# Redistributing the one-hot row construction of the gate-spreading loop across GpSimd, VectorE and ScalarE

A Trainium2 kernel in raw Bass, reviewed for correctness before it was run.

## The reference

~~~python
import math
import jax, jax.numpy as jnp
from jax import lax
import numpy as np
D_MODEL = 1024
BATCH = 1
SEQ = 256
DEPTH = 1
DEC_BATCH = 1
DEC_SEQ = 1024
PAST_LEN = 128
MIX_WIDTH = D_MODEL
ATTN_WIDTH = MIX_WIDTH // 2
FOURIER_WIDTH = MIX_WIDTH - ATTN_WIDTH
N_ATTN_HEADS = 4
ATTN_HEAD_V = ATTN_WIDTH // N_ATTN_HEADS
ATTN_HEAD_QK = ATTN_HEAD_V // 2
N_FOURIER_GROUPS = 4
FOURIER_GROUP = FOURIER_WIDTH // N_FOURIER_GROUPS
IN_PROJ_WIDTH = 3 * ATTN_WIDTH + FOURIER_WIDTH
Q_BLOCK = 128
PEER_HEADS = 8
PEER_N_KEYS = 128
PEER_N_EXPERTS = PEER_N_KEYS * PEER_N_KEYS
PEER_QUERY_DIM = 128
PEER_HALF = PEER_QUERY_DIM // 2
PEER_TOPK = 16
TOKEN_BLOCK = 128
LN_EPS = 1e-5
RMS_EPS = 1e-5
DEEPNORM_ALPHA = (2 * DEPTH) ** 0.25
DEEPNORM_BETA = (8 * DEPTH) ** -0.25
kernel_name = 'hybrid_diffattn_fnet_peer_encoder'
def layer_norm(x, g, b):
    xf = x.astype(jnp.float32)
    mu = jnp.mean(xf, axis=-1, keepdims=True)
    xc = xf - mu
    var = jnp.mean(xc * xc, axis=-1, keepdims=True)
    y = xc * lax.rsqrt(var + LN_EPS) * g.astype(jnp.float32) + b.astype(jnp.float32)
    return y.astype(x.dtype)
def alibi_slopes():
    h = jnp.arange(1, N_ATTN_HEADS + 1, dtype=jnp.float32)
    return jnp.exp2(-8.0 * h / N_ATTN_HEADS)
def lambda_init_fn(layer):
    return 0.8 - 0.6 * math.exp(-0.3 * layer)
def diff_attention(q, k, v, lam, slopes):
    B, S = q.shape[0], q.shape[1]
    nb = S // Q_BLOCK
    scale = ATTN_HEAD_QK ** -0.5
    qf = (q.astype(jnp.float32) * scale).reshape(B, nb, Q_BLOCK, N_ATTN_HEADS, 2, ATTN_HEAD_QK)
    qf = qf.transpose(1, 0, 2, 3, 4, 5)
    kf = k.astype(jnp.float32)
    kpos = jnp.arange(S, dtype=jnp.float32)
    starts = jnp.arange(nb, dtype=jnp.int32) * Q_BLOCK
    def block(args):
        qb, start = args
        s = jnp.einsum('bqhcd,bkhcd->bhcqk', qb, kf)
        qpos = (start + jnp.arange(Q_BLOCK, dtype=jnp.int32)).astype(jnp.float32)
        dist = jnp.abs(qpos[:, None] - kpos[None, :])
        s = s - (slopes[:, None, None] * dist)[None, :, None]
        p = jax.nn.softmax(s, axis=-1)
        a = p[:, :, 0] - lam * p[:, :, 1]
        return jnp.einsum('bhqk,bkhe->bqhe', a.astype(v.dtype), v)
    o = lax.map(block, (qf, starts))
    return o.transpose(1, 0, 2, 3, 4).reshape(B, S, N_ATTN_HEADS, ATTN_HEAD_V)
def head_rms_norm(o, g, out_scale):
    of = o.astype(jnp.float32)
    y = of * lax.rsqrt(jnp.mean(of * of, axis=-1, keepdims=True) + RMS_EPS) * g.astype(jnp.float32)
    return (y * out_scale).astype(o.dtype)
def fourier_mix(xf, w_f, b_f):
    z = jnp.fft.fft2(xf.astype(jnp.float32), axes=(1, 3), norm='ortho').real.astype(xf.dtype)
    return jnp.einsum('bsgc,gce->bsge', z, w_f) + b_f
def peer(x, wq, subkeys, u, v):
    B, S, D = x.shape
    xt = x.reshape(-1, TOKEN_BLOCK, D)
    def chunk(xc):
        q = (xc @ wq).reshape(TOKEN_BLOCK, PEER_HEADS, 2, PEER_HALF)
        sc = jnp.einsum('thcd,hcnd->thcn', q.astype(jnp.float32), subkeys.astype(jnp.float32))
        s_top, i_top = lax.top_k(sc, PEER_TOPK)
        cand = s_top[:, :, 0, :, None] + s_top[:, :, 1, None, :]
        cidx = i_top[:, :, 0, :, None] * PEER_N_KEYS + i_top[:, :, 1, None, :]
        cand = cand.reshape(TOKEN_BLOCK, PEER_HEADS, PEER_TOPK * PEER_TOPK)
        cidx = cidx.reshape(TOKEN_BLOCK, PEER_HEADS, PEER_TOPK * PEER_TOPK)
        best, pos = lax.top_k(cand, PEER_TOPK)
        eidx = jnp.take_along_axis(cidx, pos, axis=-1)
        g = jax.nn.softmax(best, axis=-1)
        act = jax.nn.gelu(jnp.einsum('td,thkd->thk', xc, u[eidx]).astype(jnp.float32))
        coef = (g * act).astype(xc.dtype)
        return jnp.einsum('thk,thkd->td', coef, v[eidx])
    return lax.map(chunk, xt).reshape(B, S, D)
def encoder_layer(x, layer, w_in, lq1, lk1, lq2, lk2, subln_g, w_fourier, b_fourier, w_out,
                  ln1_g, ln1_b, peer_wq, peer_subkeys, peer_u, peer_v, ln2_g, ln2_b):
    B, S, _ = x.shape
    h = x @ w_in
    q = h[..., :ATTN_WIDTH].reshape(B, S, N_ATTN_HEADS, 2, ATTN_HEAD_QK)
    k = h[..., ATTN_WIDTH:2 * ATTN_WIDTH].reshape(B, S, N_ATTN_HEADS, 2, ATTN_HEAD_QK)
    v = h[..., 2 * ATTN_WIDTH:3 * ATTN_WIDTH].reshape(B, S, N_ATTN_HEADS, ATTN_HEAD_V)
    xf = h[..., 3 * ATTN_WIDTH:].reshape(B, S, N_FOURIER_GROUPS, FOURIER_GROUP)
    linit = lambda_init_fn(layer)
    lam = (jnp.exp(jnp.sum(lq1.astype(jnp.float32) * lk1.astype(jnp.float32)))
           - jnp.exp(jnp.sum(lq2.astype(jnp.float32) * lk2.astype(jnp.float32))) + linit)
    o = diff_attention(q, k, v, lam, alibi_slopes())
    o = head_rms_norm(o, subln_g, 1.0 - linit).reshape(B, S, ATTN_WIDTH)
    f = fourier_mix(xf, w_fourier, b_fourier).reshape(B, S, FOURIER_WIDTH)
    mix = jnp.concatenate([o, f], axis=-1) @ w_out
    x = layer_norm(DEEPNORM_ALPHA * x + mix, ln1_g, ln1_b)
    x = layer_norm(DEEPNORM_ALPHA * x + peer(x, peer_wq, peer_subkeys, peer_u, peer_v), ln2_g, ln2_b)
    return x
def run_trunk(x, ln_in_g, ln_in_b, w_in, lambda_q1, lambda_k1, lambda_q2, lambda_k2, subln_g,
              w_fourier, b_fourier, w_out, ln1_g, ln1_b, peer_wq, peer_subkeys, peer_u, peer_v,
              ln2_g, ln2_b):
    x = layer_norm(x, ln_in_g, ln_in_b)
    for l in range(DEPTH):
        x = encoder_layer(x, l, w_in[l], lambda_q1[l], lambda_k1[l], lambda_q2[l], lambda_k2[l],
                          subln_g[l], w_fourier[l], b_fourier[l], w_out[l], ln1_g[l], ln1_b[l],
                          peer_wq[l], peer_subkeys[l], peer_u[l], peer_v[l], ln2_g[l], ln2_b[l])
    return x
def setup_inputs(seed: int = 0) -> dict:
    key = jax.random.key(seed)
    ks = jax.random.split(key, 24)
    f32 = jnp.float32
    def nrm(k, shape, scale):
        return jax.random.normal(k, shape, f32) * scale
    col_scale = jnp.concatenate([jnp.ones((2 * ATTN_WIDTH,), f32),
                                 jnp.full((ATTN_WIDTH + FOURIER_WIDTH,), DEEPNORM_BETA, f32)])
    return {
        'x_prompt': nrm(ks[0], (BATCH, SEQ, D_MODEL), 1.0),
        'x_sample': nrm(ks[1], (DEC_BATCH, DEC_SEQ, D_MODEL), 1.0),
        'ln_in_g': 1.0 + nrm(ks[2], (D_MODEL,), 0.02),
        'ln_in_b': nrm(ks[3], (D_MODEL,), 0.02),
        'w_in': nrm(ks[4], (DEPTH, D_MODEL, IN_PROJ_WIDTH), D_MODEL ** -0.5) * col_scale,
        'lambda_q1': nrm(ks[5], (DEPTH, ATTN_HEAD_QK), 0.1),
        'lambda_k1': nrm(ks[6], (DEPTH, ATTN_HEAD_QK), 0.1),
        'lambda_q2': nrm(ks[7], (DEPTH, ATTN_HEAD_QK), 0.1),
        'lambda_k2': nrm(ks[8], (DEPTH, ATTN_HEAD_QK), 0.1),
        'subln_g': 1.0 + nrm(ks[9], (DEPTH, ATTN_HEAD_V), 0.02),
        'w_fourier': nrm(ks[10], (DEPTH, N_FOURIER_GROUPS, FOURIER_GROUP, FOURIER_GROUP),
                         FOURIER_GROUP ** -0.5 * DEEPNORM_BETA),
        'b_fourier': nrm(ks[11], (DEPTH, N_FOURIER_GROUPS, FOURIER_GROUP), 0.02),
        'w_out': nrm(ks[12], (DEPTH, MIX_WIDTH, D_MODEL), MIX_WIDTH ** -0.5 * DEEPNORM_BETA),
        'ln1_g': 1.0 + nrm(ks[13], (DEPTH, D_MODEL), 0.02),
        'ln1_b': nrm(ks[14], (DEPTH, D_MODEL), 0.02),
        'peer_wq': nrm(ks[15], (DEPTH, D_MODEL, PEER_HEADS * PEER_QUERY_DIM), D_MODEL ** -0.5),
        'peer_subkeys': nrm(ks[16], (DEPTH, PEER_HEADS, 2, PEER_N_KEYS, PEER_HALF), PEER_HALF ** -0.5),
        'peer_u': nrm(ks[17], (DEPTH, PEER_N_EXPERTS, D_MODEL), D_MODEL ** -0.5),
        'peer_v': nrm(ks[18], (DEPTH, PEER_N_EXPERTS, D_MODEL), DEEPNORM_BETA),
        'ln2_g': 1.0 + nrm(ks[19], (DEPTH, D_MODEL), 0.02),
        'ln2_b': nrm(ks[20], (DEPTH, D_MODEL), 0.02),
    }
def reference(x_prompt, x_sample, ln_in_g, ln_in_b, w_in, lambda_q1, lambda_k1, lambda_q2,
              lambda_k2, subln_g, w_fourier, b_fourier, w_out, ln1_g, ln1_b, peer_wq,
              peer_subkeys, peer_u, peer_v, ln2_g, ln2_b):
    y_prompt = run_trunk(x_prompt, ln_in_g, ln_in_b, w_in, lambda_q1, lambda_k1, lambda_q2,
                         lambda_k2, subln_g, w_fourier, b_fourier, w_out, ln1_g, ln1_b, peer_wq,
                         peer_subkeys, peer_u, peer_v, ln2_g, ln2_b)
    y_sample = run_trunk(x_sample, ln_in_g, ln_in_b, w_in, lambda_q1, lambda_k1, lambda_q2,
                         lambda_k2, subln_g, w_fourier, b_fourier, w_out, ln1_g, ln1_b, peer_wq,
                         peer_subkeys, peer_u, peer_v, ln2_g, ln2_b)
    return (y_prompt, y_sample)
_drawn_inputs = setup_inputs
def setup_inputs(seed=0):
    import zlib
    import numpy as np
    out = dict(_drawn_inputs(seed))
    spreads = {}
    factors = {}
    for name, (base, spread) in spreads.items():
        noise = np.random.default_rng([zlib.crc32(name.encode()), seed]).standard_normal(out[name].shape)
        drawn = base * np.exp(spread * noise) if base else spread * noise
        out[name] = __import__('jax').numpy.asarray(drawn.astype(out[name].dtype))
    for name, factor in factors.items():
        out[name] = (out[name] * factor).astype(out[name].dtype)
    return out
~~~

## The kernel before

This version passed the check below.

Parts that the change does not touch are left out, as marked.

~~~python
from contextlib import ExitStack
import numpy as np
import concourse.bass as bass
from concourse import mybir
F32 = mybir.dt.float32
U32 = mybir.dt.uint32
F32R = mybir.dt.float32r
ALU = mybir.AluOpType
ACT = mybir.ActivationFunctionType
AX = mybir.AxisListType
P = 128
D = 1024
DC = D // P
S_PROMPT, S_SAMPLE = 256, 1024
NT = (S_PROMPT + S_SAMPLE) // P
T = NT * P
H = 4
HF = 4
DQK = 64
PH = 8
NK = 128
TOPK = 16
NSLOT = PH * TOPK
EPS = 1e-5
ALPHA = 2.0 ** 0.25
LAMBDA_INIT = 0.8 - 0.6
OUT_SCALE = 1.0 - LAMBDA_INIT
SLOPES = [2.0 ** (-8.0 * (h + 1) / H) for h in range(H)]
BATCHES = [(2, S_SAMPLE // P), (0, S_PROMPT // P)]
DIST_W = 2 * S_SAMPLE - P
RING = 8
NG = 4
ND = NT - NG
TD = ND * P
HN = TD // 2
NP = NK // 2
KP = NP // NG
SP_ = 2 * NSLOT // KP
GB_T = 4
NB = P // GB_T
assert KP * NG == NP and SP_ * KP == 2 * NSLOT and 2 * HN == TD and SP_ % RING == 0
NEG = -3.0e38
POOL_ORDER = "6 v0 2 v1 2 u0 3 u1 3"
DVE_ORDER = "5 g0 5 l0 a 1 g1 a 1 a l1 1 a 1 a 1 a 1"
def token_blocks():
    return [(a, min(a + 512, T)) for a in range(0, T, 512)]
def build(nc, x, ln_g, ln_b, w_in, lq1, lk1, lq2, lk2, subln_g, w_f, b_f, w_out, ln1_g, ln1_b,
          wq, skt, pu, ut, pv, ln2_g, ln2_b, dft_sample, dft_prompt, dft_chan, gates, out):
    ctx = ExitStack()
    with ctx:
        origin = (nc.sbuf_base + 31) // 32 * 32
        def sb(name, at, cols, dt=F32):
            assert origin + 4 * (at + cols) <= nc.sbuf_usable_end
            return nc.alloc_sbuf_tensor_at(name, [P, cols], dt, offset=origin + 4 * at)
        def sem(name):
            return ctx.enter_context(nc.semaphore(name))
        BIG, XLN, QK, WB, GB, SM = 0, 20480, 30720, 40960, 49152, 51200
        big = sb("big", BIG, NT * 2 * D)
        xln = sb("xln", XLN, NT * D)
        qk = sb("qk", QK, DC * T)
        wbuf = sb("wbuf", WB, 8 * D)
        gb = sb("gb", GB, 2 * D)
        ident = sb("ident", SM, P)
        idx_sb = sb("idx_sb", SM + P, (NG + 1) * P, U32)
        small = sb("small", SM + (NG + 2) * P, 1200)
        xh_sb, xl_sb = sb("xh_sb", BIG, DC * TD, F32R), sb("xl_sb", BIG + DC * TD, DC * TD, F32R)
        a_at = BIG + 2 * DC * TD
        ah_sb, al_sb = sb("ah_sb", a_at, 4 * TD, F32R), sb("al_sb", a_at + 4 * TD, 4 * TD, F32R)
        peer_at = a_at + 8 * TD
        assert peer_at + 2 * D <= XLN
# ... lines 71 to 108 left out
        gate = sm(NSLOT)
        iota_row = sm(P)
        n_mark = n_small[0]
        lam4 = sm(4 * DQK).rearrange("p (a d) -> p a d", a=4)
# ... lines 113 to 142 left out
        iu = wk(2 * PH * TOPK).bitcast(U32).rearrange("p (r k) -> p r k", r=2 * PH)
        hot = wk(16 * P).rearrange("p (w b n) -> p w b n", w=2, b=8)
        slot_t = wk(3 * P).rearrange("p (w t) -> p w t", w=3)
        idx = idx_sb[:, 0:NG * P].rearrange("p (t s) -> p t s", t=NG)
        idx_u = idx_sb[:, NG * P:]
# ... lines 148 to 166 left out
        twin = [ctx.enter_context(nc.psum_tensor(f"twin{b}", [P, 1024], F32)) for b in range(4)]
# ... lines 168 to 180 left out
        sk_in = sem("sk_in")
        const_done = sem("const_done")
        dve_chain = sem("dve_chain")
        var_done = sem("var_done")
        std_done = sem("std_done")
        ln_in_done = sem("ln_in_done")
        xt_mm, xt_ev = sem("xt_mm"), sem("xt_ev")
        qk_mm, qk_ev = sem("qk_mm"), sem("qk_ev")
        vf_mm, vf_ev = sem("vf_mm"), sem("vf_ev")
        dft_mm, dft_ev = sem("dft_mm"), sem("dft_ev")
        z_mm, z_ev = sem("z_mm"), sem("z_ev")
        f_mm, f_ev = sem("f_mm"), sem("f_ev")
        lam_dots, lam_exp = sem("lam_dots"), sem("lam_exp")
        s_mm, biased, exped, diffed = sem("s_mm"), sem("biased"), sem("exped"), sem("diffed")
        at_mm, at_ev, pv_mm, o_ev = sem("at_mm"), sem("at_ev"), sem("pv_mm"), sem("o_ev")
        ssq_done, rms_done, o_norm = sem("ssq_done"), sem("rms_done"), sem("o_norm")
        ot_mm, ot_ev = sem("ot_mm"), sem("ot_ev")
        wo_mm, wo_add = sem("wo_mm"), sem("wo_add")
        x1_done = sem("x1_done")
        x1t_mm, x1t_ev = sem("x1t_mm"), sem("x1t_ev")
        wq_mm, wq_ev = sem("wq_mm"), sem("wq_ev")
        sc_mm, sc_ev = sem("sc_mm"), sem("sc_ev")
        iota_done = sem("iota_done")
        sc_cur = sem("sc_cur")
        chain = sem("chain")
        scores_seen, slots_free = sem("scores_seen"), sem("slots_free")
        sc_used, best_sub, gate_exp = sem("sc_used"), sem("best_sub"), sem("gate_exp")
        retrieved = sem("retrieved")
        turn_mm, turn_ev = sem("turn_mm"), sem("turn_ev")
        hot_i, hot_j = sem("hot_i"), sem("hot_j")
        g_mm, g_ev = sem("g_mm"), sem("g_ev")
        g_out, g_free = sem("g_out"), sem("g_free")
        xh_mm, xh_ev, xl_ev = sem("xh_mm"), sem("xh_ev"), sem("xl_ev")
        u_in = [sem(f"u_in{e}") for e in range(2)]
        v_in = [sem(f"v_in{e}") for e in range(2)]
        g_in = sem("g_in")
        uh_done, ul_done = sem("uh_done"), sem("ul_done")
        vh_done, vl_done = sem("vh_done"), sem("vl_done")
        h_mm, hid_done = sem("h_mm"), sem("hid_done")
        gated, ah_done, al_done = sem("gated"), sem("ah_done"), sem("al_done")
        y_mm, y_add = sem("y_mm"), sem("y_add")
        started = sem("started")
        x_cur, idx_copied, y_init = sem("x_cur"), sem("idx_copied"), sem("y_init")
        acts, gacts, coefs = sem("acts"), sem("gacts"), sem("coefs")
        row_in = [sem(f"row_in{k}") for k in range(RING)]
        row_used = [sem(f"row_used{k}") for k in range(RING)]
        y_done, y_out = sem("y_done"), sem("y_out")
        block = ctx.enter_context(nc.Block())
        USES = 2 * NSLOT // RING
        def use(t, s, v):
            return t * USES + (v * NSLOT + s) // RING + 1
        @block.sync
        def _(sp):
            for t in range(NT):
                sp.dma_start(xn[:, t, :], x[t * P:(t + 1) * P, :]).then_inc(x_in[t], 16)
                if t == 1:
                    sp.dma_start(g_row, ln_g.partition_broadcast(P)).then_inc(gain_in[0], 16)
                    sp.dma_start(b_row, ln_b.partition_broadcast(P)).then_inc(gain_in[0], 16)
            w_in_v = w_in.rearrange("(c p) n -> p c n", p=P)
# ... lines 240 to 281 left out
            with sp.Fori(0, ND) as i:
                for m in range(2):
                    sp.wait_ge(g_ev, i * NB + (NB // 2 * (m + 1) + 4))
                    sp.dma_start(g_by_i[:, :, bass.ds(i * P + 64 * m, 64)], spread[m]).then_inc(g_out, 16)
                    sp.wait_ge(g_out, i * 32 + 16 * (m + 1))
# ... lines 287 to 316 left out
            sp.wait_ge(coefs, 2 * NG)
            sp.wait_ge(al_done, 2 * NP + 2)
            sp.dma_start(g_row, ln2_g.partition_broadcast(P)).then_inc(gain_in[2], 16)
            sp.dma_start(b_row, ln2_b.partition_broadcast(P)).then_inc(gain_in[2], 16)
            for t in range(NT):
                sp.wait_ge(y_done, t + 1)
                sp.dma_start(out[t * P:(t + 1) * P, :], xn[:, t, :]).then_inc(y_out, 16)
            sp.wait_ge(y_out, 16 * NT)
        @block.gpsimd
        def _(pool):
            pool.memset(ident[:, :], 0.0).then_inc(const_done, 1)
            pool.wait_ge(const_done, 1)
            pool.affine_select(out=ident[:, :], in_=ident[:, :], compare_op=ALU.not_equal, fill=1.0, base=0,
                               pattern=[[-1, P]], channel_multiplier=1).then_inc(const_done, 1)
            pool.wait_ge(dft_mm, 3 * 2 * HF)
            pool.iota(dist, pattern=[[-1, DIST_W]], base=S_SAMPLE - P, channel_multiplier=1,
                      allow_small_or_imprecise_dtypes=True).then_inc(iota_done, 1)
            pool.wait_ge(o_norm, NT)
            pool.wait_ge(ot_ev, NT)
            pool.iota(iota16, pattern=[[1, TOPK]], base=0, channel_multiplier=0,
                      allow_small_or_imprecise_dtypes=True).then_inc(iota_done, 1)
            pool.iota(iota_row, pattern=[[1, P]], base=0, channel_multiplier=0,
                      allow_small_or_imprecise_dtypes=True).then_inc(iota_done, 1)
            pool.wait_ge(iota_done, 3)
            with pool.Fori(0, ND) as i:
                pool.wait_ge(turn_ev, i + 1)
                for b in range(NB):
                    pool.wait_ge(g_mm, i * NB + b + 1)
                    pool.sem_inc(slots_free, 1)
                    for k in range(GB_T):
                        last = pool.tensor_scalar(hot[:, 1, 4 * (b % 2) + k, :], iota_row,
                                                  slot_t[:, 1, GB_T * b + k:GB_T * b + k + 1], None, ALU.is_equal)
                    last.then_inc(hot_j, 1)
            def lo_part(which, c, e):
                hi, lo, ready, done, used = ((uh_sb, ul_sb, uh_done, ul_done, h_mm),
                                             (vh_sb, vl_sb, vh_done, vl_done, y_mm))[which]
                pool.wait_ge(ready, c + 1)
                cols = slice(e * D, (e + 1) * D)
                pool.tensor_tensor(lo[:, cols], raw[:, e, :], hi[:, cols].bitcast(F32), ALU.subtract)\
                    .then_inc(done, 1)
            def tile(g, first, last):
                def copy_indices(dst, of, n):
                    pool.tensor_copy(dst, idx[:, bass.ds(of, 1), :].rearrange("p a s -> p (a s)"))\
                        .then_inc(idx_copied, 1)
                    pool.wait_ge(idx_copied, n)
                    pool.sem_inc(slots_free, 1)
                if first:
                    copy_indices(idx_u, 0, 1)
                for k in range(KP):
                    q = g * KP + k
                    s = [k * SP_]
                    def gather(n):
                        for _ in range(n):
                            v, slot = divmod(s[0], NSLOT)
                            pool.wait_ge(row_used[s[0] % RING], use(g, slot, v))
                            pool.sem_inc(slots_free, 1)
                            pool.indirect_dma_start(
                                ring[s[0] % RING], None, (pu, pv)[v],
                                bass.IndirectOffsetOnAxis(ap=(idx_u, idx_v)[v][:, slot:slot + 1], axis=0))\
                                .then_inc(row_in[s[0] % RING], 16)
                            s[0] += 1
                    if k == KP // 2 - 1:
                        copy_indices(idx_v, g, g * 2 + 2)
                    if k == KP - 1 and not last:
                        pool.wait_ge(acts, g + 1)
                        copy_indices(idx_u, g + 1, g * 2 + 3)
                    for what in POOL_ORDER.split():
# ... lines 384 to 391 left out
                    assert s[0] == (k + 1) * SP_
            pool.wait_ge(started, 1)
            for k in range(RING):
                pool.sem_inc(row_used[k], 1)
            pool.sem_inc(ul_done, 1)
            pool.sem_inc(vl_done, 2)
            for e in range(2):
                lo_part(0, e, e)
            tile(0, True, False)
            with pool.Fori(1, NG - 1) as g:
                tile(g, False, False)
            tile(NG - 1, False, True)
# ... lines 404 to 416 left out
        def _(act_e):
# ... lines 418 to 427 left out
            for m in range(8):
                for a, b in token_blocks():
                    act_e.wait_ge(qk_mm, n + 1)
                    evac(qkv[:, m, a:b], bank(n % 8)[:, 0:b - a], scale=DQK ** -0.5 if m < 4 else 1.0)\
                        .then_inc(qk_ev, 1)
                    n += 1
# ... lines 434 to 442 left out
            for n in range(3):
# ... lines 444 to 450 left out
                for g in range(HF):
# ... lines 452 to 457 left out
                    nc.scalar.activation(xt[:, 4 + g, tok:tok + w], bank(6 + m % 2)[:, 0:w], ACT.Identity,
                                         bias=bf[:, g:g + 1]).then_inc(f_ev, 1)
            u = 0
            for h in range(H):
                for t0, nt in BATCHES:
                    for qt in range(nt):
                        for c in range(2):
                            act_e.wait_ge(biased, 2 * u + c + 1)
                            keys = prob[:, c, 0:nt * P]
                            nc.scalar.activation(keys, keys, ACT.Exp, bias=nrmax[:, c:c + 1],
                                                 accum_out=psum_row[:, c:c + 1]).then_inc(exped, 1)
                        for k in range(0, nt, 4):
# ... lines 470 to 484 left out
            act_e.wait_ge(wo_mm, 2 * NT)
            for n in range(2 * NT):
                t, half = divmod(n, 2)
                act_e.wait_ge(x1t_mm, n + 1)
                evac(xt[:, 4 * half:4 * half + 4, t * P:(t + 1) * P],
                     bank(n % 8).rearrange("p (c t) -> p c t", c=4)).then_inc(x1t_ev, 1)
            n = 0
            for m in range(8):
                for a, b in token_blocks():
                    act_e.wait_ge(wq_mm, n + 1)
                    evac(qkv[:, m, a:b], bank(n % 8)[:, 0:b - a]).then_inc(wq_ev, 1)
                    n += 1
            for n in range(4 * NT):
                act_e.wait_ge(sc_mm, n + 1)
                evac(sc[:, n // 4, 512 * (n % 4):512 * (n % 4) + 512], bank(n % 8)).then_inc(sc_ev, 1)
            def load_scores(t):
                evac(scur.rearrange("p r n -> p (r n)"), sc[:, bass.ds(t, 1), :].rearrange("p a r -> p (a r)"))\
                    .then_inc(sc_cur, 1)
            def gate_exps(t):
                act_e.wait_ge(best_sub, t + 1)
                flat = best.rearrange("p h k -> p (h k)")
                nc.scalar.activation(flat, flat, ACT.Exp).then_inc(gate_exp, 1)
            act_e.wait_ge(sc_ev, 4 * NT)
            load_scores(0)
            with act_e.Fori(0, NG) as t:
                gate_exps(t)
                act_e.wait_ge(sc_used, t + 1)
                load_scores(t + 1)
            gate_exps(NG)
            def spread_tile(i, last):
                act_e.wait_ge(turn_mm, i + 1)
                act_e.wait_ge(g_mm, i * NB + 2)
                evac(slot_t, bank(0)[:, 0:3 * P].rearrange("p (w t) -> p w t", w=3)).then_inc(turn_ev, 1)
                if not last:
                    act_e.wait_ge(sc_used, i + (NG + 1))
                    load_scores(i + (NG + 1))
                for b in range(NB):
                    if b % (NB // 2) == 0:
                        act_e.wait_ge(g_free, i * 2 + b // (NB // 2) + 1)
                    act_e.wait_ge(g_mm, i * NB + b + 3)
                    t0 = GB_T * (b % (NB // 2))
                    evac(spread[b // (NB // 2)][:, :, t0:t0 + GB_T],
                         bank(4 + b % 4).rearrange("p (t j) -> p j t", t=GB_T)).then_inc(g_ev, 1)
                if not last:
                    gate_exps(i + (NG + 1))
            act_e.sem_inc(g_ev, 4)
            act_e.sem_inc(hid_done, 2)
            with act_e.Fori(0, ND - 1) as i:
                spread_tile(i, False)
            spread_tile(ND - 1, True)
            for n in range(2 * ND):
                t, half = divmod(n, 2)
                act_e.wait_ge(xh_mm, n + 1)
                evac(xh[:, 4 * half:4 * half + 4, t * P:(t + 1) * P],
                     bank(n % 8).rearrange("p (c t) -> p c t", c=4)).then_inc(xh_ev, 1)
            def hi_part(which, q, e):
                c = q * 2 + e
                if which == 0:
                    act_e.wait_ge(h_mm, c + 1)
                    act_e.wait_ge(u_in[e], q * 16 + 16)
                    evac(uh_sb[:, e * D:(e + 1) * D], raw[:, e, :]).then_inc(uh_done, 1)
                else:
                    act_e.wait_ge(y_mm, q * ND + 2 * ND)
                    act_e.wait_ge(v_in[e], q * 16 + 16)
                    evac(vh_sb[:, e * D:(e + 1) * D], raw[:, e, :]).then_inc(vh_done, 1)
            def load_x(g):
                evac(xcur, xn[:, bass.ds(g, 1), :].rearrange("p a n -> p (a n)")).then_inc(x_cur, 1)
# ... lines 552 to 591 left out
        def _(pe):
# ... lines 593 to 657 left out
            def scores(u):
                h, t0, nt, qt = units[u]
                q0, k0 = (t0 + qt) * P, t0 * P
                for c in range(2):
                    if u:
                        pe.wait_ge(biased, 2 * (u - 1) + c + 1)
                    rows = slice(c * DQK, (c + 1) * DQK)
                    for k in range(0, nt * P, 512):
                        w = min(512, nt * P - k)
                        last = nc.tensor.matmul(wide[c][:, k:k + w], qkv[rows, h, q0:q0 + P],
                                                qkv[rows, 4 + h, k0 + k:k0 + k + w], start=True, stop=True)
                    last.then_inc(s_mm, 1)
            def mix_values(u):
# ... lines 671 to 728 left out
                    if n >= 8:
                        pe.wait_ge(wq_ev, n - 7)
                    for c in range(DC):
                        last = nc.tensor.matmul(bank(n % 8)[:, 0:b - a], w8[:, m, c, :], xt[:, c, a:b],
                                                start=(c == 0), stop=(c == DC - 1))
                    last.then_inc(wq_mm, 1)
                    n += 1
            pe.wait_ge(wq_ev, 8 * len(token_blocks()))
            pe.wait_ge(sk_in, 16)
            for n in range(4 * NT):
                t, c, h4 = n // 4, (n % 4) // 2, n % 2
                if n >= 8:
                    pe.wait_ge(sc_ev, n - 7)
                rows = slice(c * DQK, (c + 1) * DQK)
                for j in range(4):
                    h = 4 * h4 + j
                    last = nc.tensor.matmul(bank(n % 8)[:, j * NK:(j + 1) * NK], qkv[rows, h, t * P:(t + 1) * P],
                                            sk[rows, h, :], start=True, stop=True)
                last.then_inc(sc_mm, 1)
            pe.wait_ge(sc_ev, 4 * NT)
            pe.sem_inc(g_mm, 2)
            pe.sem_inc(h_mm, 2)
            pe.sem_inc(y_mm, 2 * ND)
            with pe.Fori(0, ND) as i:
                pe.wait_ge(retrieved, i + (NG + 1))
                for w, m in enumerate((iab[:, 0, :], iab[:, 1, :], gate)):
                    last = nc.tensor.transpose(bank(0)[:, w * P:(w + 1) * P], m, ident[:, :])
                last.then_inc(turn_mm, 1)
                for b in range(NB):
                    pe.wait_ge(hot_i, i * NB + b + 1)
                    pe.wait_ge(hot_j, i * NB + b + 1)
                    pe.wait_ge(g_ev, i * NB + b + 1)
                    for k in range(GB_T):
                        r = 4 * (b % 2) + k
                        last = nc.tensor.matmul(bank(4 + b % 4)[:, k * P:(k + 1) * P], hot[:, 0, r, :],
                                                hot[:, 1, r, :], start=True, stop=True)
                    last.then_inc(g_mm, 1)
            pe.wait_ge(g_free, 2 * ND + 2)
            for n in range(2 * ND):
                t, half = divmod(n, 2)
                if n >= 8:
                    pe.wait_ge(xl_ev, n - 7)
                else:
                    pe.wait_ge(g_ev, ND * NB + 4)
                for c in range(4):
                    j = 4 * half + c
                    last = nc.tensor.transpose(bank(n % 8)[:, c * P:(c + 1) * P], xn[:, NG + t, j * P:(j + 1) * P],
                                               ident[:, :])
                last.then_inc(xh_mm, 1)
            pe.wait_ge(xl_ev, 2 * ND)
            def activations(q, e):
                c = q * 2 + e
                pe.wait_ge(uh_done, c + 1)
                pe.wait_ge(ul_done, c + 2)
                pe.wait_ge(hid_done, c + 1)
                for k in range(DC):
                    for lhs, rhs in ((uh, xh), (uh, xl), (ul, xh)):
                        for h in range(2):
                            last = nc.tensor.matmul(
# ... lines 788 to 818 left out
        def _(dve):
# ... lines 820 to 828 left out
            def ln_apply(which, ready):
                nc.vector.tensor_scalar(veps, mv[:, :, 1], EPS, None, ALU.add).then_inc(var_done, 1)
                dve.wait_ge(std_done, which + 1)
                link(nc.vector.reciprocal(rstd, std))
                dve.wait_ge(gain_in[which], 32)
                for t in range(NT):
                    r = xn[:, t, :]
                    link(nc.vector.tensor_scalar(r, r, mv[:, t, 0:1], rstd[:, t:t + 1], ALU.subtract, ALU.mult))
                    link(nc.vector.tensor_tensor(r, r, g_row, ALU.mult))
                    nc.vector.tensor_tensor(r, r, b_row, ALU.add).then_inc(ready, 1)
            for t in range(NT):
# ... lines 840 to 843 left out
            for a in range(2):
                link(nc.vector.tensor_tensor_reduce(lam4[:, 2 * a, :], lam4[:, 2 * a, :], lam4[:, 2 * a + 1, :],
                                                    1.0, 0.0, ALU.mult, ALU.add, lam2[:, a:a + 1]))
            nc.vector.tensor_scalar(lam2, lam2, 0.0, None, ALU.add).then_inc(lam_dots, 1)
            dve.wait_ge(lam_exp, 1)
            link(nc.vector.tensor_scalar(nlam, elam[:, 1:2], elam[:, 0:1], -LAMBDA_INIT, ALU.subtract, ALU.add))
            link(nc.vector.tensor_scalar(sub_g, sub_g, OUT_SCALE, None, ALU.mult))
            dve.wait_ge(iota_done, 1)
            link(nc.vector.tensor_scalar(bias_h, dist, -1.0, None, ALU.mult))
            link(nc.vector.tensor_tensor(dist, dist, bias_h, ALU.max))
            u = 0
# ... lines 855 to 859 left out
            for u, (h, t0, nt, qt) in enumerate(units):
                if u % NT == 0:
                    link(nc.vector.tensor_scalar(bias_h, dist, -SLOPES[h], None, ALU.mult))
                w = nt * P
                first = S_SAMPLE - P - qt * P
                for c in range(2):
                    dve.wait_ge(s_mm, 2 * u + c + 1)
                    link(nc.vector.tensor_tensor_reduce(prob[:, c, 0:w], wide[c][:, 0:w], bias_h[:, first:first + w],
                                                        1.0, -3.0e38, ALU.add, ALU.max, rmax[:, c:c + 1]))
                    nc.vector.tensor_scalar(nrmax[:, c:c + 1], rmax[:, c:c + 1], -1.0, None, ALU.mult)\
                        .then_inc(biased, 1)
                if u >= 1:
# ... lines 872 to 874 left out
                link(nc.vector.reciprocal(rinv, psum_row))
                link(nc.vector.tensor_scalar(rinv[:, 1:2], rinv[:, 1:2], nlam, None, ALU.mult))
                if u:
                    dve.wait_ge(at_mm, att_groups(u, 0))
                link(nc.vector.tensor_scalar(diff[:, 0:w], prob[:, 0, 0:w], rinv[:, 0:1], None, ALU.mult))
                nc.vector.scalar_tensor_tensor(out=diff[:, 0:w], in0=prob[:, 1, 0:w], scalar=rinv[:, 1:2],
                                               in1=diff[:, 0:w], op0=ALU.mult, op1=ALU.add).then_inc(diffed, 1)
                dve.wait_ge(diffed, u + 1)
            hh, tt0, _, qq = units[-1]
            take_output(len(units) - 1, hh, tt0 + qq)
            dve.wait_ge(o_ev, len(units))
            for t in range(NT):
                for h in range(H):
                    o = vf[:, t, 512 + h * P:512 + (h + 1) * P]
                    last = nc.vector.tensor_tensor_reduce(scratch, o, o, 1.0 / P, EPS, ALU.mult, ALU.add,
                                                          ssq[:, t * H + h:t * H + h + 1])
                    link(last)
            nc.vector.tensor_scalar(ssq, ssq, 0.0, None, ALU.add).then_inc(ssq_done, 1)
            dve.wait_ge(rms_done, 1)
            link(nc.vector.reciprocal(rrms, rms))
            for t in range(NT):
                for h in range(H):
                    o = vf[:, t, 512 + h * P:512 + (h + 1) * P]
                    last = nc.vector.scalar_tensor_tensor(out=o, in0=o, scalar=rrms[:, t * H + h:t * H + h + 1],
                                                          in1=sub_g, op0=ALU.mult, op1=ALU.mult)
                    if h < H - 1:
                        link(last)
                last.then_inc(o_norm, 1)
            for n in range(2 * NT):
# ... lines 904 to 906 left out
                nc.vector.scalar_tensor_tensor(out=r, in0=r, scalar=ALPHA, in1=bank(n % 8),
                                               op0=ALU.mult, op1=ALU.add).then_inc(wo_add, 1)
                dve.wait_ge(wo_add, n + 1)
                if half:
# ... lines 911 to 926 left out
            def retrieval(t, gathers):
# ... lines 928 to 930 left out
                def top8(k, two):
# ... lines 932 to 937 left out
                    if k == 0:
                        for v, _, row in two:
                            behind(nc.vector.match_replace(row, v[:, 0:8], row, NEG))
                def rows(r, k):
                    if r == 0 and k == 0:
                        begin()
# ... lines 944 to 955 left out
                def positions():
                    dve.wait_ge(chain, steps[0])
                    flat = posu.rearrange("p h k -> p (h k)")
                    step(nc.vector.tensor_scalar(pshift, flat, 4, None, ALU.logical_shift_right))
                    step(nc.vector.tensor_copy(pabf[:, 0, :], pshift))
                    step(nc.vector.tensor_scalar(pshift, flat, TOPK - 1, None, ALU.bitwise_and))
                    step(nc.vector.tensor_copy(pabf[:, 1, :], pshift))
                def lookup(c, part):
                    p3 = pick.rearrange("p (s a) -> p s a", a=TOPK)
                    if part == 0:
                        step(nc.vector.tensor_tensor(
                            p3, pabf[:, c, :].unsqueeze(2).broadcast_to([P, NSLOT, TOPK]),
                            iota16.unsqueeze(1).broadcast_to([P, NSLOT, TOPK]), ALU.is_equal))
                    elif part == 1:
                        shape = [P, PH, TOPK, TOPK]
                        p4 = pick.rearrange("p (h k a) -> p h k a", h=PH, k=TOPK)
                        rows = idf.rearrange("p (r k) -> p r k", r=2 * PH)[:, c * PH:(c + 1) * PH, :]
                        step(nc.vector.tensor_tensor(p4, p4, rows.unsqueeze(2).broadcast_to(shape), ALU.mult))
                    else:
                        step(nc.vector.tensor_reduce(iab[:, c, :], p3, AX.X, ALU.add))
                def indices():
                    if gathers:
                        step(nc.vector.scalar_tensor_tensor(out=eidf, in0=iab[:, 0, :], scalar=float(NK),
                                                            in1=iab[:, 1, :], op0=ALU.mult, op1=ALU.add))
                        step(nc.vector.tensor_copy(idx[:, bass.ds(t, 1), :].rearrange("p a s -> p (a s)"), eidf))
                def gates_a():
                    step(nc.vector.tensor_copy(mx8, best[:, :, 0]))
                    nc.vector.tensor_tensor(best, best, mx8.unsqueeze(2).broadcast_to([P, PH, TOPK]),
                                            ALU.subtract).then_inc(best_sub, 1)
                def gates_b():
                    dve.wait_ge(gate_exp, t + 1)
                    step(nc.vector.tensor_reduce(gsum, best, AX.X, ALU.add))
                    step(nc.vector.reciprocal(gsum, gsum))
                    dst = gates_g[:, bass.ds(t, 1), :].rearrange("p a s -> p (a s)") if gathers else gate
                    nc.vector.tensor_tensor(dst.rearrange("p (h k) -> p h k", h=PH), best,
                                            gsum.unsqueeze(2).broadcast_to([P, PH, TOPK]), ALU.mult)\
                        .then_inc(retrieved, 1)
                out_p = [lambda r=r, k=k: rows(r, k) for r in range(0, 2 * PH, 2) for k in range(2)] + [sums]
                out_p += [lambda h=h, k=k: heads(h, k) for h in range(0, PH, 2) for k in range(2)] + [positions]
                out_p += [lambda c=c, k=k: lookup(c, k) for c in range(2) for k in range(3)]
                return out_p + [indices, gates_a, gates_b]
            dve.wait_ge(iota_done, 3)
            with dve.Fori(0, NG) as t:
                for piece in retrieval(t, True):
                    piece()
                restart()
            for piece in retrieval(NG, False):
                piece()
            restart()
            def hot_rows(i, b):
                dve.wait_ge(g_mm, i * NB + b + 1)
                for k in range(GB_T):
                    t = GB_T * b + k
                    last = nc.vector.tensor_scalar(hot[:, 0, 4 * (b % 2) + k, :], iota_row, slot_t[:, 0, t:t + 1],
                                                   slot_t[:, 2, t:t + 1], ALU.is_equal, ALU.mult)
                last.then_inc(hot_i, 1)
            with dve.Fori(0, ND - 1) as i:
                dve.wait_ge(turn_ev, i + 1)
                pieces = retrieval(i + (NG + 1), False)
                for k in range(max(NB, len(pieces))):
                    if k < len(pieces):
                        pieces[k]()
                    if k < NB:
                        hot_rows(i, k)
                restart()
            dve.wait_ge(turn_ev, ND)
            for b in range(NB):
                hot_rows(ND - 1, b)
            for n in range(2 * ND):
                t, half = divmod(n, 2)
                cols = slice(t * P, (t + 1) * P)
                rows = slice(4 * half, 4 * half + 4)
                dve.wait_ge(xh_ev, n + 1)
                nc.vector.tensor_tensor(xl[:, rows, cols], bank(n % 8).rearrange("p (c t) -> p c t", c=4),
                                        xh[:, rows, cols].bitcast(F32), ALU.subtract).then_inc(xl_ev, 1)
            dve.wait_ge(xl_ev, 2 * ND)
            for t in range(ND):
                nc.vector.tensor_scalar(xn[:, NG + t, :], xn[:, NG + t, :], ALPHA, None, ALU.mult)\
                    .then_inc(y_add, 1)
            dve.sem_inc(gated, 1)
            dve.sem_inc(al_done, 2)
            dve.sem_inc(started, 1)
            def tile(g, first, last):
                y = xn[:, bass.ds(g, 1), :].rearrange("p a n -> p (a n)")
                def slot(s):
                    k, (v, c) = s % RING, divmod(s, NSLOT)
                    dve.wait_ge(row_in[k], use(g, c, v) * 16)
                    if v == 0:
                        nc.vector.tensor_tensor_reduce(ring[k], ring[k], xcur, 1.0, 0.0, ALU.mult, ALU.add,
                                                       act[:, c:c + 1]).then_inc(row_used[k], 1)
                    else:
                        if c:
                            dve.wait_ge(row_used[(c - 1) % RING], use(g, c - 1, 1) + 1)
                        nc.vector.scalar_tensor_tensor(out=y, in0=ring[k], scalar=coef[:, c:c + 1], in1=y,
                                                       op0=ALU.mult, op1=ALU.add).then_inc(row_used[k], 1)
                def coefficients():
                    for k in range(RING):
# ... lines 1053 to 1055 left out
                    nc.vector.tensor_tensor(coef, gact, gates_g[:, bass.ds(g, 1), :].rearrange("p a s -> p (a s)"),
                                            ALU.mult).then_inc(coefs, 1)
                    nc.vector.tensor_scalar(y, xcur, ALPHA, None, ALU.mult).then_inc(coefs, 1)
                    dve.wait_ge(coefs, g * 2 + 2)
                def gated_part(q, e):
                    dve.wait_ge(hid_done, q * 2 + e + 3)
                    dve.wait_ge(g_in, q * 32 + 16 * (e + 1))
                    nc.vector.tensor_tensor(hid, hid, g_in_sb, ALU.mult).then_inc(gated, 1)
                def lo_part(q, par, e):
                    dve.wait_ge(ah_done, q * 2 + e + 1)
# ... lines 1066 to 1105 left out
            ln_apply(2, y_done)
def dft_tables(n, scale):
    a = 2.0 * np.pi * ((np.arange(n)[:, None] * np.arange(n)[None, :]) % n) / n
    return np.cos(a) * scale, np.sin(a) * scale
def kernel(**inputs):
    import numpy as _np
# ... lines 1112 to 1131 left out
    for name, a in arrays.items():
        feed[f"in_{name}"] = _np.ascontiguousarray(a)
        args.append(nc.dram_tensor(f"in_{name}", a.shape, F32, kind="ExternalInput").ap())
    args.append(nc.dram_tensor("spread_gates", (NK, P, TD), F32, kind="Internal").ap())
    args.append(nc.dram_tensor("out_y", (T, D), F32, kind="ExternalOutput").ap())
    build(nc, *args)
    r = _run(nc, [feed], core_ids=[0])
    y = r.results[0]["out_y"]
    return y[None, :S_PROMPT], y[None, S_PROMPT:]
~~~

## The change

The gate-spreading loop builds two one-hot matrices per token, and the change rebalances who builds them. GpSimd now makes three of the four gate-weighted rows of each block and VectorE only the fourth, which frees VectorE for the interleaved retrieval. ScalarE makes the unweighted rows as Relu(1 - |j - n|): four Abs activations followed by one in-place Relu over the block. It runs one block ahead of its own PSUM evacuation so that the matmuls stay fed.

~~~diff
--- before.py
+++ after.py
@@ -37,8 +37,9 @@
 KP = NP // NG
 SP_ = 2 * NSLOT // KP
 GB_T = 4
 NB = P // GB_T
+HOT_G = 3
 assert KP * NG == NP and SP_ * KP == 2 * NSLOT and 2 * HN == TD and SP_ % RING == 0
 NEG = -3.0e38
 POOL_ORDER = "6 v0 2 v1 2 u0 3 u1 3"
 DVE_ORDER = "5 g0 5 l0 a 1 g1 a 1 a l1 1 a 1 a 1 a 1"
@@ -206,9 +207,10 @@
         scores_seen, slots_free = sem("scores_seen"), sem("slots_free")
         sc_used, best_sub, gate_exp = sem("sc_used"), sem("best_sub"), sem("gate_exp")
         retrieved = sem("retrieved")
         turn_mm, turn_ev = sem("turn_mm"), sem("turn_ev")
-        hot_i, hot_j = sem("hot_i"), sem("hot_j")
+        hot_g, hot_v, hot_j = sem("hot_g"), sem("hot_v"), sem("hot_j")
+        hot_dist = sem("hot_dist")
         g_mm, g_ev = sem("g_mm"), sem("g_ev")
         g_out, g_free = sem("g_out"), sem("g_free")
         xh_mm, xh_ev, xl_ev = sem("xh_mm"), sem("xh_ev"), sem("xl_ev")
         u_in = [sem(f"u_in{e}") for e in range(2)]
@@ -342,12 +344,13 @@
                 pool.wait_ge(turn_ev, i + 1)
                 for b in range(NB):
                     pool.wait_ge(g_mm, i * NB + b + 1)
                     pool.sem_inc(slots_free, 1)
-                    for k in range(GB_T):
-                        last = pool.tensor_scalar(hot[:, 1, 4 * (b % 2) + k, :], iota_row,
-                                                  slot_t[:, 1, GB_T * b + k:GB_T * b + k + 1], None, ALU.is_equal)
-                    last.then_inc(hot_j, 1)
+                    for k in range(HOT_G):
+                        t = GB_T * b + k
+                        last = pool.tensor_scalar(hot[:, 0, 4 * (b % 2) + k, :], iota_row, slot_t[:, 0, t:t + 1],
+                                                  slot_t[:, 2, t:t + 1], ALU.is_equal, ALU.mult)
+                    last.then_inc(hot_g, 1)
             def lo_part(which, c, e):
                 hi, lo, ready, done, used = ((uh_sb, ul_sb, uh_done, ul_done, h_mm),
                                              (vh_sb, vl_sb, vh_done, vl_done, y_mm))[which]
                 pool.wait_ge(ready, c + 1)
@@ -510,16 +513,30 @@
                 gate_exps(t)
                 act_e.wait_ge(sc_used, t + 1)
                 load_scores(t + 1)
             gate_exps(NG)
+            def hot_j_rows(i, b):
+                act_e.wait_ge(g_mm, i * NB + b + 1)
+                for k in range(GB_T):
+                    t = GB_T * b + k
+                    last = nc.scalar.activation(hot[:, 1, 4 * (b % 2) + k, :], iota_row, ACT.Abs,
+                                                bias=slot_t[:, 1, t:t + 1], scale=-1.0)
+                last.then_inc(hot_dist, 1)
+                act_e.wait_ge(hot_dist, i * NB + b + 1)
+                rows = hot[:, 1, 4 * (b % 2):4 * (b % 2) + GB_T, :]
+                nc.scalar.activation(rows, rows, ACT.Relu, bias=iota_row[:, 1:2], scale=-1.0).then_inc(hot_j, 1)
             def spread_tile(i, last):
                 act_e.wait_ge(turn_mm, i + 1)
                 act_e.wait_ge(g_mm, i * NB + 2)
                 evac(slot_t, bank(0)[:, 0:3 * P].rearrange("p (w t) -> p w t", w=3)).then_inc(turn_ev, 1)
+                act_e.wait_ge(turn_ev, i + 1)
                 if not last:
                     act_e.wait_ge(sc_used, i + (NG + 1))
                     load_scores(i + (NG + 1))
+                hot_j_rows(i, 0)
                 for b in range(NB):
+                    if b + 1 < NB:
+                        hot_j_rows(i, b + 1)
                     if b % (NB // 2) == 0:
                         act_e.wait_ge(g_free, i * 2 + b // (NB // 2) + 1)
                     act_e.wait_ge(g_mm, i * NB + b + 3)
                     t0 = GB_T * (b % (NB // 2))
@@ -754,9 +771,10 @@
                 for w, m in enumerate((iab[:, 0, :], iab[:, 1, :], gate)):
                     last = nc.tensor.transpose(bank(0)[:, w * P:(w + 1) * P], m, ident[:, :])
                 last.then_inc(turn_mm, 1)
                 for b in range(NB):
-                    pe.wait_ge(hot_i, i * NB + b + 1)
+                    pe.wait_ge(hot_g, i * NB + b + 1)
+                    pe.wait_ge(hot_v, i * NB + b + 1)
                     pe.wait_ge(hot_j, i * NB + b + 1)
                     pe.wait_ge(g_ev, i * NB + b + 1)
                     for k in range(GB_T):
                         r = 4 * (b % 2) + k
@@ -1003,13 +1021,13 @@
                 piece()
             restart()
             def hot_rows(i, b):
                 dve.wait_ge(g_mm, i * NB + b + 1)
-                for k in range(GB_T):
+                for k in range(HOT_G, GB_T):
                     t = GB_T * b + k
                     last = nc.vector.tensor_scalar(hot[:, 0, 4 * (b % 2) + k, :], iota_row, slot_t[:, 0, t:t + 1],
                                                    slot_t[:, 2, t:t + 1], ALU.is_equal, ALU.mult)
-                last.then_inc(hot_i, 1)
+                last.then_inc(hot_v, 1)
             with dve.Fori(0, ND - 1) as i:
                 dve.wait_ge(turn_ev, i + 1)
                 pieces = retrieval(i + (NG + 1), False)
                 for k in range(max(NB, len(pieces))):
~~~

## The check

The check is the build for the chip, then a run in the instruction-level simulator with its race detector on. The run must end, and the outputs must be finite and agree with the reference within bounds. The ways it can end:

A. it passes
B. a data race: two accesses to the same memory (SBUF, PSUM or DRAM) that nothing orders, a PSUM bank conflict among them
C. a semaphore race: a wait that different increments can meet, or an increment or clear that is not ordered with a wait and can change what the wait sees
D. deadlock or hang: instructions wait on each other for ever, whether the build finds the cycle, the simulator stops, or the run times out
E. NaN or inf turns up in an output or on the way
F. wrong values: finite, but they differ from the reference by more than the check allows
G. a read of memory that was never written or still holds another tile's data, or an access out of bounds
H. the build refuses the kernel: no space, an operand or instruction that the hardware rules do not allow, or a check of the builder such as low-precision accumulation
I. the chip stops the program with an error

## The review, before the run

Constants: NB = 32, ND = 6, NG = 4. `g_mm` starts at 2 and `g_ev` at 4, by `sem_inc`.

**Reuse of `hot`.** Block b uses half b%2, last read by block b-2. All three writers wait for `g_mm >= i*NB+b+1`. With the initial 2, that means i*32+b-1 finished blocks, so block b-2 is done. The first block of a new tile waits for 32i+1, which covers block 30 of the previous tile. In `hot[:, 0]`, GpSimd writes k = 0..2 and VectorE writes k = 3, into disjoint rows. ScalarE alone writes `hot[:, 1]`.

**Producer to matmul.** PE waits for `hot_g`, `hot_v` and `hot_j`, each at i*NB+b+1. Each has one incrementing engine and one increment per block, 192 in all. The increment sits on the last instruction of each group, as in the earlier version. No visible use of `hot_i` remains.

**ScalarE on its own results.** `slot_t` is written by `evac(slot_t, ...)` and read as a bias by the Abs instructions. The new `act_e.wait_ge(turn_ev, i + 1)` orders these. Abs to Relu is ordered by `hot_dist`, incremented once per block by the fourth Abs and awaited at i*NB+b+1. Relu in place uses identical input and output patterns, as `gate_exps` already does.

**Overwriting `slot_t` and bank 0.** ScalarE rewrites `slot_t` only after `g_mm >= i*NB+2`, meaning every block of the previous tiles has finished. Each block followed all three one-hot signals, so GpSimd's reads of columns 0 and 2, VectorE's reads and ScalarE's bias reads are over. PE's next transposes into `bank(0)` follow blocks whose producers waited for `turn_ev`, so the old evacuation is finished.

**`iota_row` on ScalarE.** There is no direct wait on `iota_done`. However, ScalarE has waited for `sc_used`, which VectorE raises in `retrieval`, after `dve.wait_ge(iota_done, 3)`. The edge is transitive. The tile is allocated before `n_mark`, outside the part of `small` that later code may reuse.

**Deadlock.** ScalarE issues rows 0 and 1, then waits for `g_mm >= 32i+3` (block 0). PE needs only rows 0 and `g_ev >= 32i+1`, already covered by the four credits. In steady state, rows b+1 wait for block b-1, whose completion the preceding evacuation already required. Evacuation b then needs block b, whose rows were issued a step earlier. `load_scores` still precedes these rows, so VectorE's retrieval can start.

VectorE has 35 pieces. The 32 hot-row calls end at k = 31, before `gates_a` at 33 and `gates_b` at 34. ScalarE's late `gate_exps` therefore closes no cycle. The last tile uses Python integers with the same formulas.

**PSUM spread banks.** `bank(4 + b % 4)` keeps its `g_ev` and `g_mm` waits. The `g_free` protection of `spread` is unchanged.

**Numerics.** Abs computes |slot - n| with scale -1. Relu computes 1 - that, with bias `iota_row[:, 1:2]`, which holds 1.0 on every partition because the iota has base 0, step 1 and channel multiplier 0. Integer distances give exactly 1 at zero and 0 elsewhere. The gate multiplies only the `hot[:, 0]` side, so the product is unchanged. The Trainium skill's page "ScalarE: Activation LUTs" lists abs and relu as fillers in every table set, so an active Exp set serves them.

**Operands.** All are fp32 in SBUF, and the bias is [128, 1]. GpSimd's two pointer scalars share a dtype, and nothing of its touches PSUM. The Relu pattern is [128, 4, 128]. Two semaphores are added in net.

The place that deserves least trust is `hot_j_rows`: ScalarE depends on its own semaphores and on PE progress while also draining PSUM for PE. The counts close there. What remains is the unseen code, such as a hidden user of `hot_j` expecting GpSimd's signal, and builder limits on Abs or on registers in the larger loop.

Chances: A 89%, B 3%, C 1%, D 2%, E 0.5%, F 2%, G 0.5%, H 2%, I 0%.

Forecast: A

## The result

The version passed the check.

## Why

The run passed with the race detector on, and the accesses taken up below can be ordered from the printed lines. NB is 32 and ND is 6. `g_mm` starts at 2 and `g_ev` at 4.

**Halves of `hot`.** All three writers of block b wait for `g_mm >= i * NB + b + 1`. With the starting 2, that means 32i + b - 1 blocks are complete, so block b - 2, the last reader of that half, is finished. GpSimd writes rows k = 0 to 2 of `hot[:, 0]`, VectorE row 3, and ScalarE all of `hot[:, 1]`. One more starting credit on `g_mm` would let a writer overtake the matmuls still reading its half (not run).

**Rows before matmuls.** PE waits separately for `hot_g`, `hot_v` and `hot_j`. Each comes from one engine, once per block, 192 times in all. Had GpSimd and VectorE shared one semaphore at the old count, either engine's increment could have met the wait while the other's rows were missing (not run).

**ScalarE behind itself.** The Abs instructions take `bias=slot_t[:, 1, t:t + 1]`, which ScalarE has just written. `act_e.wait_ge(turn_ev, i + 1)` orders that pair. Relu reads in place what four Abs wrote, and `act_e.wait_ge(hot_dist, i * NB + b + 1)` orders that one. Without either wait, only program order on one engine would stand between write and read (not run).

**`slot_t` used again.** ScalarE rewrites it after `act_e.wait_ge(g_mm, i * NB + 2)`, when all 32i earlier blocks are complete. Each block waited for its three row signals, so every read of the old `slot_t` is over.

**No cycle.** ScalarE both makes PE's operands and drains PE's banks. The evacuation of block b waits for `g_mm >= 32i + b + 3`, so block b must be complete. Its rows were issued earlier: row set 0 before the loop, row set b + 1 at the head of trip b. The wait of row set b + 1 is `g_mm >= 32i + b + 2`, the same value that the evacuation of block b - 1 already met. If the rows of block b came after the evacuation wait of block b, ScalarE would wait for PE and PE for `hot_j` (not run).

VectorE closes no cycle either. `load_scores` precedes the rows. The retrieval has 35 pieces, and `gates_b`, which needs the late `gate_exps`, is piece 34, after the last hot-row call at k = 31.

**Numbers.** `scale=-1.0` and the slot bias give |slot - n|. The Relu gives 1 minus that, with `iota_row[:, 1:2]` as the bias. The iota has base 0, step 1 and channel multiplier 0, so that column is 1.0 on every partition. Integer distances give 1 at zero and 0 elsewhere. Column 0 as bias would make every row zero (not run). The gate is applied only in `hot[:, 0]`, so the product is the earlier one, with the rows of both sides built by a different split of engines.

The evidence does not settle whether the kernel became faster, nor how close any wait comes to binding. The lines left out are covered only by the pass itself.

## On a chip

The skill page "ScalarE: Activation LUTs" puts relu and abs in every table set, but gives them a budget of 1 ULP, so exact 0 and 1 from Abs followed by Relu on a chip is not shown here; the simulator run shows only outputs within the check's bounds. Whether moving rows to GpSimd and ScalarE saves time on a chip rests on nothing shown.

## The review in hindsight

The forecast was right. The deciding step was the deadlock paragraph. It set the wait of row set b + 1 beside the preceding evacuation's wait and saw that the second already required block b - 1, so the look-ahead adds no new dependence on PE. The second strong step was pairing each same-engine read on ScalarE with its own new wait, `turn_ev` for `slot_t` and `hot_dist` for the Relu.

One link was argued through a line that is not printed. The review says that `sc_used` carries the ordering of `iota_row` to ScalarE, because VectorE raises it in `retrieval`, but no printed line shows that increment. A printed edge exists: `gates_a` ends in `.then_inc(best_sub, 1)` after `dve.wait_ge(iota_done, 3)`, and `gate_exps` waits for `best_sub` before the spreading loop starts. The conclusion stands.

The numerics were checked at the right place, down to the origin of the 1.0 in `iota_row[:, 1:2]`.

## What to carry to other kernels

When one producer's rows are split over several engines, give each engine its own semaphore and have the consumer wait for each, as this version does. When an engine that drains a consumer's results also begins to make its operands, write out both waits per trip and check that operands for block b are issued before the wait on block b's result. When an engine newly reads what it wrote itself, look for a completion wait between the two: the skill's VectorE page reports stale reads without one, ScalarE's accumulator output used as the next `scale` among them.
